# A change to a kernel

A Trainium2 kernel in raw Bass. Each change is traced through the code before it is run; then its result is given, and at the end why.

## The inputs

From the reference program:

~~~python
D_MODEL = 1024
BATCH = 1
SEQ = 1024
DEPTH = 2
DEC_BATCH = 8
DEC_SEQ = 8
PAST_LEN = 1024
PAGE_SIZE = 128
N_SB_LAYERS = (DEPTH + 1) // 2
N_RET_LAYERS = DEPTH // 2
H_A = 8
HD_A = 64
W_A = H_A * HD_A
SB_BIAS_INIT = -6.0
H_B = 4
DK_B = 128
DV_B = 128
F_B = H_B * DK_B
W_B = H_B * DV_B
H_C = 4
DK_C = 256
DV_C = 512
QK_C = H_C * DK_C
W_C = H_C * DV_C
W_EVEN_IN = 4 * W_A + 2 * F_B + 2 * W_B
W_EVEN_MIX = W_A + W_B
W_ODD_IN = 2 * QK_C + 2 * W_C
SPLITS_EVEN = (W_A, 2 * W_A, 3 * W_A, 4 * W_A, 4 * W_A + F_B, 4 * W_A + 2 * F_B, 4 * W_A + 2 * F_B + W_B)
SPLITS_ODD = (QK_C, 2 * QK_C, 2 * QK_C + W_C)
Q_BLOCK = 128
HGRN_CHUNK = 64
RET_CHUNK = 128
ROPE_BASE = 10000.0
NORM_EPS = 1e-6
kernel_name = 'stickbreak_hgrn2_retention_decoder_step'
_drawn_inputs = setup_inputs
def setup_inputs(seed: int = 0) -> dict:
    key = jax.random.key(seed)
    ks = jax.random.split(key, 17)
    f32 = jnp.float32
    n_pages = PAST_LEN // PAGE_SIZE
    n_used = DEC_BATCH * n_pages
    n_pool = (5 * n_used + 3) // 4
    nrm = jax.random.normal
    x_prompt = nrm(ks[0], (BATCH, SEQ, D_MODEL), f32)
    x_sample = nrm(ks[1], (DEC_BATCH, DEC_SEQ, D_MODEL), f32)
    cache_k = nrm(ks[2], (N_SB_LAYERS, n_pool, PAGE_SIZE, H_A, HD_A), f32)
    cache_v = nrm(ks[3], (N_SB_LAYERS, n_pool, PAGE_SIZE, H_A, HD_A), f32)
    page_table = jax.random.permutation(ks[4], n_pool)[:n_used].reshape(DEC_BATCH, n_pages).astype(jnp.int32)
    state_hgrn = 0.5 * nrm(ks[5], (N_SB_LAYERS, DEC_BATCH, H_B, DK_B, DV_B), f32)
    state_ret = 0.5 * nrm(ks[6], (N_RET_LAYERS, DEC_BATCH, H_C, DK_C, DV_C), f32)
    norm_g = 1.0 + 0.1 * nrm(ks[7], (DEPTH, D_MODEL), f32)
    w_in_even = nrm(ks[8], (N_SB_LAYERS, D_MODEL, W_EVEN_IN), f32) * D_MODEL ** -0.5
    w_out_even = nrm(ks[9], (N_SB_LAYERS, W_EVEN_MIX, D_MODEL), f32) * W_EVEN_MIX ** -0.5
    q_norm_g = 1.0 + 0.1 * nrm(ks[10], (N_SB_LAYERS, HD_A), f32)
    k_norm_g = 1.0 + 0.1 * nrm(ks[11], (N_SB_LAYERS, HD_A), f32)
    sb_logit_bias = SB_BIAS_INIT + 0.1 * nrm(ks[16], (N_SB_LAYERS, H_A), f32)
    hgrn_lower_bounds = 0.5 * nrm(ks[12], (N_SB_LAYERS + 1, F_B), f32)
    hgrn_out_norm_g = 1.0 + 0.1 * nrm(ks[13], (N_SB_LAYERS, DV_B), f32)
    w_in_odd = nrm(ks[14], (N_RET_LAYERS, D_MODEL, W_ODD_IN), f32) * D_MODEL ** -0.5
    w_out_odd = nrm(ks[15], (N_RET_LAYERS, W_C, D_MODEL), f32) * W_C ** -0.5
    return {'x_prompt': x_prompt, 'x_sample': x_sample, 'cache_k': cache_k, 'cache_v': cache_v,
            'page_table': page_table, 'state_hgrn': state_hgrn, 'state_ret': state_ret,
            'norm_g': norm_g, 'w_in_even': w_in_even, 'w_out_even': w_out_even,
            'q_norm_g': q_norm_g, 'k_norm_g': k_norm_g, 'sb_logit_bias': sb_logit_bias,
            'hgrn_lower_bounds': hgrn_lower_bounds,
            'hgrn_out_norm_g': hgrn_out_norm_g, 'w_in_odd': w_in_odd, 'w_out_odd': w_out_odd}
def setup_inputs(seed=0):
    import zlib
    import numpy as np
    out = dict(_drawn_inputs(seed))
    spreads = {}
    factors = {'q_norm_g': 64.0, 'sb_logit_bias': 64.0, 'cache_k': 8.0, 'cache_v': 8.0}
    for name, (base, spread) in spreads.items():
        noise = np.random.default_rng([zlib.crc32(name.encode()), seed]).standard_normal(out[name].shape)
        drawn = base * np.exp(spread * noise) if base else spread * noise
        out[name] = __import__('jax').numpy.asarray(drawn.astype(out[name].dtype))
    for name, factor in factors.items():
        out[name] = (out[name] * factor).astype(out[name].dtype)
    return out
~~~

## The kernel

This version passes the check below. Parts that the changes do not touch are left out, as marked.

~~~python
from contextlib import ExitStack, contextmanager
import numpy as np
import concourse.bass as bass
from concourse import mybir
F32 = mybir.dt.float32
F32R = mybir.dt.float32r
I32 = mybir.dt.int32
ACT = mybir.ActivationFunctionType
ALU = mybir.AluOpType
AX_X = mybir.AxisListType.X
P = 128
D = 1024
KD = D // P
TP = 1024
NS, LS = 8, 8
TS = NS * LS
T = TP + TS
NT = TP // P + 1
HA, DA = 8, 64
# ... lines 20 to 22 left out
HC, DK, DV = 4, 256, 512
WC = HC * DV
PAGE = 128
NPAGE = 8
# ... lines 27 to 31 left out
WBLK = 256
# ... lines 33 to 43 left out
def by_head(x):
    full = x.rearrange("f t -> (f t)")
    nr = x.shape[0] // (HC * P)
    prompt = full[0:x.shape[0] * TP].rearrange("(h p c r t) -> h p c r t", p=P, h=HC, r=nr, t=P)
    sample = full[x.shape[0] * TP:].rearrange("(p h r t) -> h p r t", p=P, h=HC, r=nr)
    return prompt, sample
def rows_of(t):
    return P if t < NT - 1 else TS
UNITS = {"norm": NT, "copy": NT, "silu_tm": NT, "silu": 12, "plain": 12, "rotary": 12}
BY_VECTOR = ("norm", "copy", "rotary")
BY_TOKEN = ("norm", "copy", "silu_tm")
NSLOT = 4
NBANK = 6
NSTAGE = 3
def project_in(nc, tag, x_of, gain_dram, weight, segments, consts, qk_gain_dram=None):
    with nc.cleanup_on_exit(), ExitStack() as ctx:
        sb = lambda n, s, d=F32: ctx.enter_context(nc.sbuf_tensor(f"{tag}_{n}", s, d))
        sem = lambda n: nc.alloc_semaphore(f"{tag}_{n}")
# ... lines 62 to 68 stand in the diff
        square = sb("square", [P, D])
        ssum = sb("ssum", [P, NT])
        std = sb("std", [P, NT])
        rstd = sb("rstd", [P, NT])
        gain = sb("gain", [P, KD])
        h_f = sb("h_f", [P, 2, 4, P])
        ident = sb("ident", [P, P])
        eps = sb("eps", [P, 1])
        raw = sb("raw", [P, 2, KD // 2, WBLK])
        w_hi = sb("w_hi", [P, NSLOT, KD, WBLK], F32R)
        w_lo = sb("w_lo", [P, NSLOT, KD, WBLK], F32R)
        stage_tm = sb("stage_tm", [P, NSTAGE, 2 * WBLK])
        if even:
            stage_fm = sb("stage_fm", [P, 2, T])
            qk_gain = sb("qk_gain", [P, 2, DA])
            head_sq = sb("head_sq", [P, 2, 2 * WBLK])
# ... lines 85 to 87 left out
            head_n = sb("head_n", [P, 2, 2 * WBLK])
        else:
            stage_rot = sb("stage_rot", [P, 2, 2, T])
            cos = sb("cos", [P, T])
            sin = sb("sin", [P, T])
# ... lines 93 to 95 left out
        sumsq_done, std_done, rstd_done, xn_done = sem("sumsq"), sem("std"), sem("rstd"), sem("xn")
        turned, gained, hi_done, lo_done = sem("turned"), sem("gained"), sem("hi"), sem("lo")
# ... lines 98 to 104 stand in the diff
        left_fm = [sem("left_fm0"), sem("left_fm1")]
        eps_set = sem("eps_set")
# ... lines 107 to 112 left out
        def starts():
            at = dict(pair=0, unit=0, tm=0, fm=0, norm=0, staged=0)
            for kind, n, place in segments:
# ... lines 116 to 118 left out
                at["tm"] += n * UNITS[kind] * (kind in BY_TOKEN)
# ... lines 120 to 155 left out
        def _(pool):
            pool.sem_inc(w_used, 2)
            with pool.Fori(0, NBLK // NSLOT) as turn_of_slots:
                for slot in range(NSLOT):
                    if slot % 2 == 0:
                        pool.wait_ge(w_used, 2 * turn_of_slots + slot // 2 + 2)
                    for half in range(2):
                        r = raw[:, half, :, :]
                        hi = w_hi[:, slot, half * 4:half * 4 + 4, :]
                        lo = w_lo[:, slot, half * 4:half * 4 + 4, :]
                        pool.wait_ge(raw_in[half], 16 * NSLOT * turn_of_slots + 16 * slot + 16)
                        pool.sem_inc(w_at_hand, 1)
                        nc.gpsimd.tensor_copy(hi, r).then_inc(w_hi_done, 1)
                        pool.wait_ge(w_hi_done, 2 * NSLOT * turn_of_slots + 2 * slot + half + 1)
                        nc.gpsimd.tensor_tensor(lo, r, hi.bitcast(F32), ALU.subtract).then_inc(w_split, 1)
        @block.tensor
        def _(pe):
# ... lines 173 to 182 left out
            def product(out, pairs, opens_pair):
                for j, (stationary, moving) in enumerate(pairs):
# ... lines 185 to 187 left out
                return mm.then_inc(full, 1)
            def parts(h, w):
                return ((h[0], w[0]), (h[0], w[1]), (h[1], w[0]))
            def tiles_of(kind, j):
                if kind in BY_TOKEN:
# ... lines 193 to 195 left out
            def unit(kind, at, it, sub, u):
                pe.wait_ge(free, it * UNITS[kind] + (at["unit"] + u + 1))
# ... lines 198 to 208 stand in the diff
                    g0, gn = GROUPS[g]
                    out = of[:, 0:gn]
                    cols = slice(f * P, f * P + P)
                    ops = [(w, h) for c in range(KD)
                           for h, w in parts((h_hi[:, c, g0:g0 + gn], h_lo[:, c, g0:g0 + gn]),
                                             (w_hi[:, 2 * pair + s, c, cols], w_lo[:, 2 * pair + s, c, cols]))]
                product(out, ops, u == 0)
            pe.sem_inc(free, NBANK)
# ... lines 217 to 220 left out
            early_units = UNITS[first] if first in BY_TOKEN else UNITS[first] // 2
            for t in range(NT):
                transpose_tile(t)
                while early < min(NBANK, early_units) and tiles_of(first, early) <= t - 1:
                    if early == 0:
                        pe.wait_ge(w_split, 4 if first in BY_TOKEN else 2)
# ... lines 227 to 233 stand in the diff
                    pe.wait_ge(free, at["unit"] + NBANK)
                was_by_vector = kind in BY_VECTOR
                with two_by_two(pe, n) as pairs:
                    for it, sub in pairs:
                        for u in range(UNITS[kind]):
                            if kind in BY_TOKEN:
# ... lines 240 to 243 left out
                            if at["pair"] or sub or u >= early:
                                unit(kind, at, it, sub, u)
        @block.scalar
        def _(act):
            for i in range(NSTAGE):
                act.sem_inc(left_tm[i], 16)
            for i in range(2):
                act.sem_inc(left_fm[i], 16)
            def cast_hi(t, k):
                r = rows_of(t)
                act.wait_ge(gained, 2 * t + k + 1)
                nc.scalar.copy(h_hi[:, 4 * k:4 * k + 4, t * P:t * P + r], h_f[:, k, :, 0:r]).then_inc(hi_done, 1)
            def act_unit(kind, place, at, it, sub, u):
                j = u % 6
                r = rows_of(u) if kind in BY_TOKEN else P
                src = bank[(at["unit"] + sub * UNITS[kind] + u) % NBANK]
# ... lines 260 to 269 stand in the diff
                    nc.scalar.activation(head_std[0:r, two, :], head_ss[0:r, two, :], ACT.Sqrt,
                                         bias=eps[0:r, :], scale=1.0 / DA).then_inc(head_std_done, 1)
                    act.wait_ge(staged, it * UNITS[kind] + (at["staged"] + u + 1) + 1)
# ... lines 273 to 279 stand in the diff
                if kind in BY_TOKEN:
                    for s in range(2):
                        act.dma_start(place(u, it * 2 * WBLK + s * WBLK),
                                      stage_tm[0:r, slot, s * WBLK:(s + 1) * WBLK]).then_inc(left_tm[slot], 16)
                s = u // 6
                if kind in ("silu", "plain"):
# ... lines 286 to 289 left out
                    act.wait_ge(full, this)
                    if g == 0:
                        act.wait_ge(left_fm[slot], it * 32 + 16 * ((at["fm"] + row) // 2) + 16)
                    nc.scalar.activation(stage_fm[:, slot, g0:g0 + gn], src[:, 0:gn],
                                         ACT.Silu if kind == "silu" else ACT.Copy).then_inc(free, 1)
                    if g == 2:
                        act.wait_ge(free, this + NBANK)
                        act.dma_start(place(it * 4 + row), stage_fm[:, slot, :]).then_inc(left_fm[slot], 16)
                if kind == "rotary" and j == 5:
# ... lines 299 to 305 left out
                    act.dma_start(sample[head], stage_rot[:, s, :, TP:T]).then_inc(left_fm[s], 16)
# ... lines 307 to 320 left out
            for kind, n, place, at in starts():
                with two_by_two(act, n) as pairs:
                    for it, sub in pairs:
                        for u in range(UNITS[kind]):
                            act_unit(kind, place, at, it, sub, u)
            tm = sum(n * UNITS[k] for k, n, _ in segments if k in BY_TOKEN)
            fm = sum(n * {"silu": 4, "plain": 4, "rotary": 2}.get(k, 0) for k, n, _ in segments)
            for i in range(NSTAGE):
                act.wait_ge(left_tm[i], 32 * (tm // NSTAGE) + 16)
            for i in range(2):
                act.wait_ge(left_fm[i], (16 if even else 48) * (fm // 2) + 16)
        @block.vector
        def _(dve):
# ... lines 334 to 339 stand in the diff
                    dve.wait_ge(turned, 2 * t + k + 1)
                    if t >= 1:
                        dve.wait_ge(lo_done, 2 * t + k - 1)
                        dve.wait_ge(hi_done, 2 * t + k - 1)
                    dve.tensor_tensor(h_f[:, k, :, 0:r], turn[k][:, :, 0:r],
                                      gain[:, 4 * k:4 * k + 4].unsqueeze(2).to_broadcast([P, 4, r]), ALU.mult).then_inc(gained, 1)
                for k in range(2):
                    hi = h_hi[:, 4 * k:4 * k + 4, t * P:t * P + r]
# ... lines 348 to 353 stand in the diff
                r = rows_of(u) if kind in BY_TOKEN else P
                src = bank[(at["unit"] + sub * UNITS[kind] + u) % NBANK]
# ... lines 356 to 361 stand in the diff
                    dve.wait_ge(head_sq_done, nth)
                    dve.tensor_reduce(head_ss[0:r, two, :], heads(head_sq[0:r, two, :]), AX_X, ALU.add).then_inc(head_ss_done, 1)
# ... lines 364 to 366 left out
                    dve.tensor_tensor(heads(head_n[0:r, two, :]), heads(src[0:r, :]),
                                      head_rstd[0:r, two, :].unsqueeze(2).to_broadcast([r, HA, DA]), ALU.mult).then_inc(free, 1)
                    dve.wait_ge(free, this + NBANK)
# ... lines 370 to 372 left out
                elif kind == "copy":
                    dve.wait_ge(full, this)
                    dve.wait_ge(left_tm[slot], slot_left)
                    dve.tensor_copy(stage_tm[0:r, slot, :], src[0:r, :]).then_inc(free, 1)
                elif j % 2 == 1:
# ... lines 378 to 382 left out
                    dve.wait_ge(full, this)
# ... lines 384 to 388 left out
                    dve.wait_ge(free, this + NBANK)
                    if j == 1:
                        dve.wait_ge(left_fm[s], it * 48 + 48 * (at["fm"] // 2) + 16)
                    dve.tensor_tensor(stage_rot[:, s, 0, g0:g0 + gn], rot[:, 0, 0:gn], rot[:, 2, 0:gn], ALU.subtract).then_inc(staged, 1)
                    dve.tensor_tensor(stage_rot[:, s, 1, g0:g0 + gn], rot[:, 3, 0:gn], rot[:, 1, 0:gn], ALU.add).then_inc(staged, 1)
            dve.wait_ge(const_in, NCONST)
            for t in range(NT):
                r = rows_of(t)
# ... lines 397 to 403 left out
                if t >= 1:
                    gain_and_split(t - 1)
# ... lines 406 to 412 stand in the diff
                                dve_unit(kind, at, it, sub, u, norm_segments)
                norm_segments += kind == "norm"
class Pages:
    def __init__(self, nc, ctx, cache_k, cache_v, page_table):
        sb = lambda n, s, d=F32: ctx.enter_context(nc.sbuf_tensor(n, s, d))
# ... lines 418 to 442 left out
def attend_prompt(nc, q_tm, k_tm, v_tm, gate_fm, bias_dram, mix_fm, consts, pages):
    with nc.cleanup_on_exit(), ExitStack() as ctx:
        sb = lambda n, s, d=F32: ctx.enter_context(nc.sbuf_tensor(f"ap_{n}", s, d))
        sem = lambda n: nc.alloc_semaphore(f"ap_{n}")
        NQ = 512
        NZ, NX, ND, NW = 6, 6, 5, 3
# ... lines 449 to 479 left out
        summed, w_done, pv_done = sem("summed"), sem("w"), sem("pv")
# ... lines 481 to 489 left out
        def _(sp):
# ... lines 491 to 493 left out
            for p in range(NPAIR):
                cols = slice(p * P, p * P + P)
# ... lines 496 to 508 left out
        def _(pool):
            with pool.Fori(0, NPAIR) as p:
                for i in range(NSTEP):
                    lo, m = steps[i][3], i % ND
# ... lines 513 to 520 left out
        def _(pe):
# ... lines 522 to 526 left out
            with pe.Fori(0, NPAIR) as p:
# ... lines 528 to 535 left out
                for k in range(-1, NS2 + 2):
                    i = 2 * (k + 1)
                    if i < NSTEP:
                        _, half, kb, lo = steps[i]
                        pe.wait_ge(w_done, NSTEP * p + i + 2)
                        keys, queries = slice(kb * P, kb * P + P), slice(half * NQ + lo, (half + 1) * NQ)
                        for j, (kk, qq) in enumerate(((qk_hi, qk_hi), (qk_hi, qk_lo), (qk_lo, qk_hi))):
                            for e in range(2):
                                rows = slice(DA * e, DA * e + DA)
# ... lines 545 to 552 left out
                    for j in (2 * k - 4, 2 * k - 3):
                        if not 0 <= j < NSTEP:
                            continue
                        e, half, kb, lo = steps[j]
                        rows = slice(DA * e, DA * e + DA)
# ... lines 558 to 562 left out
                    for j in (2 * k - 2, 2 * k - 1):
                        if not 0 <= j < NSTEP:
                            continue
                        lo = steps[j][3]
# ... lines 567 to 578 left out
        def _(act):
# ... lines 580 to 585 left out
            with act.Fori(0, NPAIR) as p:
# ... lines 587 to 592 left out
                def weigh(j):
                    e, _, _, lo = steps[j]
# ... lines 595 to 614 left out
        def _(dve):
# ... lines 616 to 621 left out
            with dve.Fori(0, NPAIR) as p:
# ... lines 623 to 627 left out
                for i in range(4):
                    hi = turned_to(qk_hi, i).bitcast(F32)
# ... lines 630 to 633 left out
                def cap(i):
                    e, _, _, lo = steps[i]
# ... lines 636 to 640 left out
                def drop(j):
                    e, _, _, lo = steps[j]
# ... lines 643 to 654 left out
                def finish(j):
                    e, half, _, _ = steps[j]
                    rows = slice(DA * e, DA * e + DA)
                    cols = slice(half * NQ, half * NQ + NQ)
# ... lines 659 to 672 left out
def attend_samples(nc, q_tm, k_tm, v_tm, gate_fm, bias_dram, mix_fm, consts, pages):
    with nc.cleanup_on_exit(), ExitStack() as ctx:
        sb = lambda n, s, d=F32: ctx.enter_context(nc.sbuf_tensor(f"as_{n}", s, d))
        sem = lambda n: nc.alloc_semaphore(f"as_{n}")
        ps = lambda n, s: ctx.enter_context(nc.psum_tensor(f"as_{n}", s, F32))
        HP = HA // 2
        ROWS, NU = HA * LS, 2 * NPAGE
# ... lines 680 to 691 left out
        gate, mix = sb("gate", [P, HP, TS]), sb("mix", [P, HP, TS])
# ... lines 693 to 739 left out
        def _(pool):
# ... lines 741 to 744 left out
            with pool.Fori(0, NTURN) as it:
                for i in range(2):
                    pool.wait_ge(new_logits, 2 * it + 1)
                    for s in range(2):
                        for e in range(2):
                            rows = slice(DA * e, DA * e + DA)
# ... lines 751 to 955 left out
def hgrn(nc, q_fm, f_fm, v_tm, gate_fm, bounds, out_gain, state_in, state_prompt, state_samples, mix_fm, consts):
    with nc.cleanup_on_exit(), ExitStack() as ctx:
        sb = lambda n, s, d=F32: ctx.enter_context(nc.sbuf_tensor(f"hg_{n}", s, d))
        two = lambda n, s: [sb(f"{n}{i}", s) for i in range(2)]
        sem = lambda n: nc.alloc_semaphore(f"hg_{n}")
        ps = lambda n, s: ctx.enter_context(nc.psum_tensor(f"hg_{n}", s, F32))
        NL, NCH, NG = 7, TP // P, 2
        NSLOT = NL + 2
# ... lines 964 to 988 left out
        on, mix = sb("on", [P, 4 * P]), sb("mix", [P, T])
# ... lines 990 to 1098 left out
        def _(act):
# ... lines 1100 to 1130 left out
            def squares(h, g):
                src, _, tok = outputs_of(g)
# ... lines 1133 to 1136 left out
            def scales(h, g):
                _, ss, tok = outputs_of(g)
# ... lines 1139 to 1173 left out
        def _(dve):
# ... lines 1175 to 1188 left out
            def pick(h, l):
# ... lines 1190 to 1194 left out
                for g in range(NG):
                    ins = dve.copy_predicated(scores[h % 2][:, 4 * g:4 * g + 4, :], mask, sc[2 * (l % 2) + g][:])
# ... lines 1197 to 1209 left out
            def scores_slot(h, l):
# ... lines 1211 to 1216 left out
                if l == 1:
# ... lines 1218 to 1220 left out
                    for bb, tt, n in zip(chunks(b[h]), chunks(tail), (P, LS)):
                        ins = dve.tensor_tensor(tt, bb[:, :, n - 1:].to_broadcast([P, bb.shape[1], n]), bb, ALU.subtract)
# ... lines 1223 to 1230 left out
            def finish(h, g):
                src, _, tok = outputs_of(g)
# ... lines 1233 to 1283 left out
        def _(pe):
            pe.wait_ge(const_in, NCONST)
            def scores_slot(h, l):
# ... lines 1287 to 1295 left out
                for c in range(NCH):
                    tok = slice(c * P, c * P + P)
# ... lines 1298 to 1306 left out
            def rest(h):
# ... lines 1308 to 1344 left out
                for c in range(NCH):
                    tok = slice(c * P, c * P + P)
# ... lines 1347 to 1352 left out
                def sums(g):
                    _, ss, tok = outputs_of(g)
                    pe.wait_ge(sq_done, 3 * h + g + 1)
                    pe.matmul(ss, ones[:], sq[g % 2][:, 0:tok.stop - tok.start], start=True, stop=True).then_inc(sum_done, 1)
# ... lines 1357 to 1379 left out
def project_out_alone(nc, tag, mix_fm, weight, x_of, y_of):
    with nc.cleanup_on_exit(), ExitStack() as ctx:
        sb = lambda n, s, d=F32: ctx.enter_context(nc.sbuf_tensor(f"{tag}_{n}", s, d))
        sem = lambda n: nc.alloc_semaphore(f"{tag}_{n}")
        K, NH = weight.shape[0] // P, D // 512
        NRAW = 4
        bank = [[ctx.enter_context(nc.psum_tensor(f"{tag}_bank{s}{n}", [P, 512], F32)) for n in range(NH)] for s in range(2)]
        raw = sb("raw", [P, NRAW, D])
        w_hi, w_lo = sb("w_hi", [P, K, D], F32R), sb("w_lo", [P, K, D], F32R)
        mix = sb("mix", [P, 2, K, P])
        m_hi, m_lo = sb("m_hi", [P, 2, K, P], F32R), sb("m_lo", [P, 2, K, P], F32R)
        xy = sb("xy", [P, 2, D])
        raw_in = [sem(f"raw{i}") for i in range(NRAW)]
# ... lines 1393 to 1399 stand in the diff
        NTURN = (NT - 1) // 2
        def later(turn):
# ... lines 1402 to 1405 left out
        def _(sp):
            def load(t, slot, r, turn):
                if later(turn):
                    sp.wait_ge(m_split, t - 1)
                sp.dma_start(mix[:, slot, :, 0:r], mix_cols[:, :, bass.ds(t * P, r)]).then_inc(mix_in[slot], 16)
            for c in range(K):
# ... lines 1412 to 1423 left out
        def _(pool):
            def load(t, slot, r, turn):
                if later(turn):
                    pool.wait_ge(y_left[slot], 16 * turn)
                pool.dma_start(xy[0:r, slot, :], x_of(t)).then_inc(x_in[slot], 16)
            for c in range(1, K, 2):
                if c < 4:
                    load(c // 2, c // 2, P, 0)
                r, hi = raw[:, c % NRAW, :], w_hi[:, c, :]
                pool.wait_ge(raw_in[c % NRAW], 16 * (c // NRAW) + 16)
                nc.gpsimd.tensor_copy(hi, r).then_inc(odd_hi, 1)
                pool.wait_ge(odd_hi, c // 2 + 1)
                nc.gpsimd.tensor_tensor(w_lo[:, c, :], r, hi.bitcast(F32), ALU.subtract).then_inc(odd_split, 1)
            with pool.Fori(1, NTURN) as it:
                for slot in range(2):
                    load(2 * it + slot, slot, P, it)
            load(NT - 1, 0, TS, NTURN)
# ... lines 1441 to 1451 stand in the diff
                pe.wait_ge(added, t - 1)
                for c in range(K):
                    mm = chunk(slot, c, r)
                mm.then_inc(full, 1)
            pe.wait_ge(m_split, 2)
            for c in range(K):
                pe.wait_ge(*split_by(c))
                for slot in range(2):
                    mm = chunk(slot, c, P)
                    if c == K - 1:
                        mm.then_inc(full, 1)
# ... lines 1463 to 1467 left out
        def _(act):
            def split_hi(t, slot, r, turn):
                act.wait_ge(mix_in[slot], 16 * turn + 16)
                if later(turn):
                    act.wait_ge(full, t - 1)
                nc.scalar.copy(m_hi[:, slot, :, 0:r], mix[:, slot, :, 0:r]).then_inc(m_hi_done, 1)
            def store(t, slot, r):
                act.wait_ge(added, t + 1)
                act.dma_start(y_of(t), xy[0:r, slot, :]).then_inc(y_left[slot], 16)
            split_hi(0, 0, P, 0)
            split_hi(1, 1, P, 0)
            for c in range(0, K, 2):
                act.wait_ge(raw_in[c % NRAW], 16 * (c // NRAW) + 16)
                nc.scalar.copy(w_hi[:, c, :], raw[:, c % NRAW, :]).then_inc(even_hi, 1)
# ... lines 1482 to 1490 left out
            act.wait_ge(y_left[1], 16 * NTURN)
        @block.vector
# ... lines 1493 to 1506 stand in the diff
            for c in range(0, K, 2):
                dve.wait_ge(even_hi, c // 2 + 1)
                dve.tensor_tensor(w_lo[:, c, :], raw[:, c % NRAW, :], w_hi[:, c, :].bitcast(F32), ALU.subtract).then_inc(even_split, 1)
            with dve.Fori(1, NTURN) as it:
                for slot in range(2):
                    split_lo(2 * it + slot, slot, P)
                    add(2 * it + slot - 2, slot, P, it - 1)
            split_lo(NT - 1, 0, TS)
            add(NT - 3, 0, P, NTURN - 1)
            add(NT - 2, 1, P, NTURN - 1)
            add(NT - 1, 0, TS, NTURN)
# ... lines 1518 to 1520 left out
def retention_out(nc, q_fm, k_fm, v_tm, g_tm, state_in, state_prompt, state_samples, mix_fm, consts, weight, x_of, y_of):
    with nc.cleanup_on_exit(), ExitStack() as ctx:
        sb = lambda n, s, d=F32: ctx.enter_context(nc.sbuf_tensor(f"rt_{n}", s, d))
        sem = lambda n: nc.alloc_semaphore(f"rt_{n}")
        ps = lambda n, s: ctx.enter_context(nc.psum_tensor(f"rt_{n}", s, F32))
        NCH, J, R = TP // P, DK // P, DV // P
        NGRP, SEQS = 2, NS // 2
        ROWS = SEQS * LS
        NSTEP = HC * NCH
        NQ, NV = 3, 3
# ... lines 1531 to 1535 left out
        tr = ps("tr", [P, R, P])
        yp = [ps("y0", [P, 512]), ps("y1", [P, 512])]
# ... lines 1538 to 1542 left out
        eps, pick = sb("eps", [P, 1]), sb("pick", [P, ROWS])
# ... lines 1544 to 1552 left out
        state = sb("state", [P, J, DV])
        s0 = [sb(f"s0{i}", [P, J, DV]) for i in range(SEQS)]
        s1 = [sb(f"s1{i}", [P, J, DV]) for i in range(2)]
# ... lines 1556 to 1562 stand in the diff
        y_r, raw_r = y[:].bitcast(F32R), raw[:].bitcast(F32R)
        vs_hi, vs_lo = (raw_r[0:TS, r:r + 2, :].rearrange("t a n -> t (a n)").rearrange("t (h n) -> t h n", h=HC) for r in (0, 2))
        raw_of = lambda h: raw if h else y[:, 3:3 + R, :]
# ... lines 1566 to 1571 left out
        raw_in, y_in = [sem(f"raw_in{i}") for i in range(R)], [sem(f"y_in{t}") for t in range(NT)]
# ... lines 1573 to 1577 left out
        kt_done, kd_rounded, kd_split = sem("kt"), sem("kd_rounded"), sem("kd_split")
        v_rounded, v_split, qd_done = sem("v_rounded"), sem("v_split"), sem("qd")
        o_done, u_done, us_done = sem("o"), sem("u"), sem("us")
# ... lines 1581 to 1587 stand in the diff
        (q_cols, q_cols_s), (k_cols, k_cols_s) = by_head(q_fm), by_head(k_fm)
        v_rows, g_rows = (t.rearrange("t (h n) -> t h n", n=DV) for t in (v_tm, g_tm))
        w_rows = weight.rearrange("(c p) n -> p c n", p=P)
# ... lines 1591 to 1596 left out
        unit_of = {x: m for m, x in enumerate(units)}
        outs = [(n // NCH, t) for n in range(NSTEP) for t in ((6, NT - 1) if n % NCH == 6 else (n % NCH,))]
        out_of = {x: i for i, x in enumerate(outs)}
# ... lines 1600 to 1609 left out
        def stack_rows(seq, part):
            at = seq % SEQS * ROWS + part * LS
            return slice(at, at + LS)
        def parts_of(m):
            kind, n = units[m]
# ... lines 1615 to 1621 stand in the diff
                h, c = divmod(n, NCH)
                for dst, src in ((q, q_cols), (k, k_cols)):
                    sp.dma_start(dst[:, n % NQ], src[h, :, c]).then_inc(qk_in[n % NQ], 16)
# ... lines 1625 to 1633 left out
            def load_gs(h, grp):
                at = TP + grp * ROWS
                for s in range(SEQS):
                    sp.dma_start(g_s[s * ROWS:(s + 1) * ROWS, grp, :], g_rows[at:at + ROWS, h]).then_inc(gs_in[grp], 16)
            def load_raw(h):
                for r in range(R):
                    sp.dma_start(raw_of(h)[:, r, :], w_rows[:, h * R + r, :]).then_inc(raw_in[r], 16)
            def load_y(t):
                sp.dma_start(y[0:rows_of(t), t, :], x_of(t)).then_inc(y_in[t], 16)
            load_qk(0)
            load_v(0)
            for dst, src in ((q_s, q_cols_s), (k_s, k_cols_s)):
                sp.dma_start(dst, src.rearrange("h p j t -> p h j t")).then_inc(smp_qk, 16)
            sp.dma_start(v_s[:], v_rows[TP:T]).then_inc(smp_v, 16)
# ... lines 1648 to 1709 left out
        def _(pool):
# ... lines 1711 to 1714 left out
            def stack_keys(seq):
                rows, grp = slice(seq * LS, seq * LS + LS), seq // SEQS
# ... lines 1717 to 1746 left out
        def _(pe):
# ... lines 1748 to 1761 left out
            def turn_out(m):
                pe.wait_ge(gated, m + 1)
                if m:
                    pe.wait_ge(m_split, m)
                for r in range(R):
                    part = og[:, m % 2, r * P:r * P + P]
                    if units[m][0] == "step":
                        mm = pe.transpose(tr[:, r, :], part, ident[:])
                    else:
                        mm = pe.matmul(tr[:, r, 0:ROWS], part, pick[:], start=(r == 0), stop=True, skip_group_check=True)
                mm.then_inc(tr_done, 1)
            def sample_outputs(h, grp):
# ... lines 1774 to 1777 left out
                rows, out = slice(grp * ROWS, (grp + 1) * ROWS), o[m % 2]
                for s in range(SEQS):
                    pe.matmul(out[s * ROWS:(s + 1) * ROWS, :], scm_s[rows, h, rows], v_s[rows, h], start=True, stop=False,
                              skip_group_check=True, tile_position=(grp * ROWS, s * ROWS))
                for j in range(J):
                    for s in range(SEQS):
                        mm = pe.matmul(out[s * ROWS:(s + 1) * ROWS, :], qd_s[:, h, j, rows], s0[s][:, j], start=False,
# ... lines 1785 to 1794 stand in the diff
                        pe.wait_ge(added, 2 * (n_out - 1) + half + 1)
                    else:
                        pe.wait_ge(first_ks, HC)
# ... lines 1798 to 1806 stand in the diff
            pe.wait_ge(table_in, NTABLE)
            scores(0)
# ... lines 1809 to 1819 left out
            for n in range(NSTEP):
# ... lines 1821 to 1854 left out
                grp, rows = c // SEQS, slice(c % SEQS * ROWS, c % SEQS * ROWS + 3 * LS)
# ... lines 1856 to 1870 left out
        def _(act):
# ... lines 1872 to 1900 left out
            def round_mix(m):
# ... lines 1902 to 1906 left out
                hi, _, src = parts_of(m)
# ... lines 1908 to 1917 left out
            def stack(seq):
                rows, grp = slice(seq * LS, seq * LS + LS), seq // SEQS
# ... lines 1920 to 1925 left out
            for h in range(HC):
                act.wait_ge(first_kt, HC)
                src = yp[h // 2][0:TS, h % 2 * DK:(h % 2 + 1) * DK].rearrange("t (j n) -> t j n", j=J)
# ... lines 1929 to 1952 left out
        def _(dve):
            nc.vector.memset(eps[:], EPS).then_inc(eps_set, 1)
            def prepare(n):
# ... lines 1956 to 1961 left out
                dve.scalar_tensor_tensor(kd_lo[:, n % 2], kt, k_dec[:, h:h + 1], kd_hi[:, n % 2].bitcast(F32),
                                         ALU.mult, ALU.subtract).then_inc(kd_split, 1)
                dve.wait_ge(scm_rounded, n + 1)
                dve.tensor_tensor(scm_lo[:, n % 2], scm[:, n % 2], scm_hi[:, n % 2].bitcast(F32), ALU.subtract).then_inc(scm_split, 1)
# ... lines 1966 to 1975 left out
            def split_mix(m):
                hi, lo, src = parts_of(m)
                dve.wait_ge(m_rounded, m + 1)
                dve.tensor_tensor(lo, src, hi.bitcast(F32), ALU.subtract).then_inc(m_split, 1)
            def split_weights(h):
                for r in range(0, R, 2):
                    dve.wait_ge(w_rounded, R * h + r + 1)
                    dve.tensor_tensor(w_lo[:, r, :], raw_of(h)[:, r, :], w_hi[:, r, :].bitcast(F32), ALU.subtract).then_inc(w_split_d, 1)
            def add(h, t):
                rows = rows_of(t)
                if h == 0:
                    dve.wait_ge(y_in[t], 16)
                for half in range(2):
                    cols = slice(half * 512, half * 512 + 512)
# ... lines 1990 to 1995 stand in the diff
            dve.wait_ge(table_s_in, 16)
            dve.wait_ge(first_sc, 1)
            dve.tensor_tensor(scm_s[:], u[0][0:TS, 0:HC * TS].rearrange("t (h s) -> t h s", h=HC), decay_s, ALU.mult).then_inc(first_scm, 1)
            for h in range(HC):
                src = yp[h // 2][0:TS, h % 2 * DK:(h % 2 + 1) * DK].rearrange("t (j n) -> t j n", j=J)
                dve.wait_ge(first_ks_hi, HC)
                dve.scalar_tensor_tensor(ks_lo[:, h], src, k_dec_s[:, h:h + 1], ks_hi[:, h].bitcast(F32),
                                         ALU.mult, ALU.subtract).then_inc(first_ks, 1)
            dve.wait_ge(first_vs_hi, 1)
            dve.tensor_tensor(vs_lo, v_s[:], vs_hi.bitcast(F32), ALU.subtract).then_inc(first_vs, 1)
            prepare(1)
            for n in range(NSTEP):
# ... lines 2008 to 2010 left out
                for j in range(J):
# ... lines 2012 to 2014 left out
                    else:
                        dve.wait_ge(state_done, J * (n - 1) + j + 1)
                        dve.scalar_tensor_tensor(state[:, j], state[:, j], gamma[h] ** P, u[j][:], ALU.mult, ALU.add).then_inc(state_done, 1)
# ... lines 2018 to 2030 left out
                for j in range(J):
                    dve.wait_ge(us_done, J * n + j + 1)
                    dve.scalar_tensor_tensor(s1[n % 2][:, j], s0[c % SEQS][:, j], gamma[h] ** LS, u[j][:], ALU.mult, ALU.add).then_inc(s1_done, 1)
# ... lines 2034 to 2056 left out
def shape_tables():
# ... lines 2058 to 2087 left out
    rows = lambda x, n=P: np.broadcast_to(x, (n, *x.shape)).reshape(n, -1)
# ... lines 2089 to 2154 left out
~~~

## The check

Each version is built for the chip and then run in the instruction-level simulator with its race detector on. The run must end, and the outputs must be finite and agree with the reference within bounds. A version can fail by a data race, a semaphore race, a deadlock, NaN or inf, wrong values, a read of memory that it has not written, or a refusal by the build. The simulator fills memory that was never written with NaN and refuses most reads of bytes that still belong to an earlier tile.

## Change 1, to the kernel above

~~~diff
--- before.py
+++ after.py
@@ -62,7 +62,7 @@
         even = tag == "even"
         bank = [ctx.enter_context(nc.psum_tensor(f"{tag}_bank{i}", [P, 512], F32)) for i in range(NBANK)]
         turn = [ctx.enter_context(nc.psum_tensor(f"{tag}_turn{i}", [P, 4, P], F32)) for i in range(2)]
-        h_hi = sb("h_hi", [P, KD, T], F32R)
+        h_hi = sb("h_hi", [P, KD, T + TS], F32R)
         h_lo = sb("h_lo", [P, KD, T], F32R)
         x_in = sb("x_in", [P, 2, D])
         x_n = sb("x_n", [P, 2, D])
@@ -98,7 +98,7 @@
         raw_in = [sem("raw0"), sem("raw1")]
         w_hi_done, w_split, w_used = sem("w_hi"), sem("w_split"), sem("w_used")
         w_at_hand = sem("w_at_hand")
-        full = sem("full")
+        full, lowered, folded = sem("full"), sem("lowered"), sem("folded")
         free = sem("free")
         staged = sem("staged")
         left_tm = [sem(f"left_tm{i}") for i in range(NSTAGE)]
@@ -198,11 +198,14 @@
                 of = bank[(at["unit"] + sub * UNITS[kind] + u) % NBANK]
                 pair = (at["pair"] + sub) % 2
                 if kind in BY_TOKEN:
-                    tok = slice(u * P, u * P + rows_of(u))
-                    out = of[0:rows_of(u), :].rearrange("t (s n) -> t s n", s=2)
+                    tok = slice(u * P, u * P + P)
+                    out = of.rearrange("t (s n) -> t s n", s=2)
                     ws = slice(2 * pair, 2 * pair + 2)
-                    ops = [(h, w) for c in range(KD)
-                           for h, w in parts((h_hi[:, c, tok], h_lo[:, c, tok]), (w_hi[:, ws, c, :], w_lo[:, ws, c, :]))]
+                    if u < NT - 1:
+                        ops = [(h, w) for c in range(KD)
+                               for h, w in parts((h_hi[:, c, tok], h_lo[:, c, tok]), (w_hi[:, ws, c, :], w_lo[:, ws, c, :]))]
+                    else:
+                        ops = [(h_hi[:, c, tok], w[:, ws, c, :]) for c in range(KD) for w in (w_hi, w_lo)]
                 else:
                     s, j = divmod(u, 6)
                     g, f = (j // 2, j % 2) if kind == "rotary" else (j % 3, j // 3)
@@ -227,7 +230,7 @@
                     pe.wait_ge(lo_done, 2 * tiles_of(first, early))
                     unit(first, first_at, 0, 0, early)
                     early += 1
-            pe.wait_ge(lo_done, 2 * NT)
+            pe.wait_ge(lo_done, 2 * NT + 2)
             was_by_vector = True
             for kind, n, _, at in starts():
                 if (kind in BY_VECTOR) != was_by_vector:
@@ -260,10 +263,11 @@
                 this = it * UNITS[kind] + (at["unit"] + u + 1)
                 slot = u % NSTAGE
                 slot_left = it * (32 * UNITS[kind] // NSTAGE) + 32 * ((at["tm"] + u) // NSTAGE) + 16
+                ready = (full, this) if u < NT - 1 or kind not in BY_TOKEN else (folded, it + (at["tm"] // NT + sub + 1) + 1)
                 if kind == "norm":
                     nth = it * UNITS[kind] + (at["norm"] + u + 1)
                     two = (at["norm"] + u) % 2
-                    act.wait_ge(full, this)
+                    act.wait_ge(*ready)
                     act.wait_ge(head_ss_done, nth)
                     nc.scalar.activation(head_sq[0:r, two, :], src[0:r, :], ACT.Square).then_inc(head_sq_done, 1)
                     act.wait_ge(head_ss_done, nth + 2)
@@ -273,7 +277,7 @@
                 elif kind == "copy":
                     act.wait_ge(free, this + NBANK)
                 elif kind == "silu_tm":
-                    act.wait_ge(full, this)
+                    act.wait_ge(*ready)
                     act.wait_ge(left_tm[slot], slot_left)
                     nc.scalar.activation(stage_tm[0:r, slot, :], src[0:r, :], ACT.Silu).then_inc(free, 1)
                     act.wait_ge(free, this + NBANK)
@@ -334,6 +338,7 @@
             nc.vector.memset(eps[:], EPS).then_inc(eps_set, 1)
             dve.sem_inc(head_ss_done, 2)
             dve.sem_inc(staged, 1)
+            dve.sem_inc(folded, 1)
             def gain_and_split(t):
                 r = rows_of(t)
                 for k in range(2):
@@ -348,6 +353,8 @@
                     dve.wait_ge(hi_done, 2 * t + k + 1)
                     dve.tensor_tensor(h_lo[:, 4 * k:4 * k + 4, t * P:t * P + r], h_f[:, k, :, 0:r],
                                       hi.bitcast(F32), ALU.subtract).then_inc(lo_done, 1)
+                    if t == NT - 1:
+                        dve.tensor_tensor(h_hi[:, 4 * k:4 * k + 4, T:T + TS], h_f[:, k, :, 0:r], hi.bitcast(F32), ALU.subtract).then_inc(lo_done, 1)
             heads = lambda x: x.rearrange("p (h d) -> p h d", d=DA)
             def dve_unit(kind, at, it, sub, u, norm_segments):
                 s, j = divmod(u, 6)
@@ -356,6 +363,15 @@
                 this = it * UNITS[kind] + (at["unit"] + u + 1)
                 slot = u % NSTAGE
                 slot_left = it * (32 * UNITS[kind] // NSTAGE) + 32 * ((at["tm"] + u) // NSTAGE) + 16
+                if kind in BY_TOKEN and u == NT - 1:
+                    dve.wait_ge(full, this)
+                    dve.wait_ge(folded, it + (at["tm"] // NT + sub + 1))
+                    dve.tensor_copy(square[0:TS, 0:2 * WBLK], src[TS:P, :]).then_inc(lowered, 1)
+                    dve.wait_ge(lowered, it + (at["tm"] // NT + sub + 1))
+                    dve.tensor_tensor(src[0:TS, :], src[0:TS, :], square[0:TS, 0:2 * WBLK], ALU.add).then_inc(folded, 1)
+                    dve.wait_ge(folded, it + (at["tm"] // NT + sub + 1) + 1)
+                if kind == "silu_tm":
+                    return
                 if kind == "norm":
                     nth = it * UNITS[kind] + (at["norm"] + u + 1)
                     two = (at["norm"] + u) % 2
@@ -406,7 +422,7 @@
             gain_and_split(NT - 1)
             norm_segments = 0
             for kind, n, _, at in starts():
-                if kind in BY_VECTOR:
+                if kind in BY_VECTOR or kind in BY_TOKEN:
                     with two_by_two(dve, n) as pairs:
                         for it, sub in pairs:
                             for u in range(UNITS[kind]):
@@ -1393,7 +1409,7 @@
         mix_in, x_in, y_left = ([sem(f"{n}{i}") for i in range(2)] for n in ("mix", "x", "left"))
         even_hi, even_split, odd_hi, odd_split = sem("even_hi"), sem("even_split"), sem("odd_hi"), sem("odd_split")
         m_hi_done, m_split = sem("m_hi"), sem("m_split")
-        full, added = sem("full"), sem("added")
+        full, added, summed = sem("full"), sem("added"), sem("summed")
         block = ctx.enter_context(nc.Block())
         w_rows = weight.rearrange("(c p) n -> p c n", p=P)
         mix_cols = mix_fm.rearrange("(c p) t -> p c t", p=P)
@@ -1441,11 +1457,12 @@
         @block.tensor
         def _(pe):
             def chunk(slot, c, r):
-                hi, lo = m_hi[:, slot, c, 0:r], m_lo[:, slot, c, 0:r]
-                for j, (m, w) in enumerate(((hi, w_hi), (hi, w_lo), (lo, w_hi))):
+                hi, lo = m_hi[:, slot, c, :], m_lo[:, slot, c, :]
+                ops = ((hi, w_hi), (hi, w_lo), (lo, w_hi)) if r == P else ((hi, w_hi), (hi, w_lo))
+                for j, (m, w) in enumerate(ops):
                     for n in range(NH):
-                        mm = pe.matmul(bank[slot][n][0:r, :], m, w[:, c, n * 512:n * 512 + 512],
-                                       start=(c == 0 and j == 0), stop=(c == K - 1 and j == 2))
+                        mm = pe.matmul(bank[slot][n][:], m, w[:, c, n * 512:n * 512 + 512],
+                                       start=(c == 0 and j == 0), stop=(c == K - 1 and j == len(ops) - 1))
                 return mm
             def product(t, slot, r):
                 pe.wait_ge(m_split, t + 1)
@@ -1493,14 +1510,19 @@
         def _(dve):
             def split_lo(t, slot, r):
                 hi = m_hi[:, slot, :, 0:r]
+                lo = m_lo[:, slot, :, :] if r == P else m_hi[:, slot, :, r:2 * r]
                 dve.wait_ge(m_hi_done, t + 1)
-                dve.tensor_tensor(m_lo[:, slot, :, 0:r], mix[:, slot, :, 0:r], hi.bitcast(F32), ALU.subtract).then_inc(m_split, 1)
+                dve.tensor_tensor(lo, mix[:, slot, :, 0:r], hi.bitcast(F32), ALU.subtract).then_inc(m_split, 1)
             def add(t, slot, r, turn):
                 dve.wait_ge(full, t + 1)
                 dve.wait_ge(x_in[slot], 16 * turn + 16)
                 for n in range(NH):
                     cols = slice(n * 512, n * 512 + 512)
                     ins = dve.tensor_tensor(xy[0:r, slot, cols], bank[slot][n][0:r, :], xy[0:r, slot, cols], ALU.add)
+                    if r < P:
+                        ins.then_inc(summed, 1)
+                        dve.wait_ge(summed, n + 1)
+                        ins = dve.tensor_tensor(xy[0:r, slot, cols], bank[slot][n][r:2 * r, :], xy[0:r, slot, cols], ALU.add)
                 ins.then_inc(added, 1)
             split_lo(0, 0, P)
             split_lo(1, 1, P)
@@ -1556,7 +1578,7 @@
         ss, rs = sb("ss", [P, 2]), sb("rs", [P, 2])
         og = sb("og", [P, 2, DV])
         m_hi, m_lo = sb("m_hi", [P, 2, R, P], F32R), sb("m_lo", [P, 2, R, P], F32R)
-        ms_hi, ms_lo = sb("ms_hi", [P, R, TS], F32R), sb("ms_lo", [P, R, TS], F32R)
+        ms = sb("ms", [P, R, 2 * TS], F32R)
         raw = sb("raw", [P, R, D])
         w_hi, w_lo = sb("w_hi", [P, R, D], F32R), sb("w_lo", [P, R, D], F32R)
         y = sb("y", [P, NT, D])
@@ -1581,7 +1603,7 @@
         sq_done, ln_done, rs_done, gated, state_done, s1_done = (sem(n) for n in ("sq", "ln", "rs", "gated", "state", "s1"))
         tr_done, m_rounded, m_split = sem("tr"), sem("m_rounded"), sem("m_split")
         w_rounded, w_split_d, w_split_p, w_used = sem("w_rounded"), sem("w_split_d"), sem("w_split_p"), sem("w_used")
-        full, added = sem("full"), sem("added")
+        full, added, summed = sem("full"), sem("added"), sem("summed")
         s1_left = [sem(f"s1_left{i}") for i in range(2)]
         state_left, y_left = sem("state_left"), sem("y_left")
         block = ctx.enter_context(nc.Block())
@@ -1615,7 +1637,8 @@
             if kind == "step":
                 return m_hi[:, n % 2], m_lo[:, n % 2], tr[:]
             cols = slice(n % NGRP * ROWS, (n % NGRP + 1) * ROWS)
-            return ms_hi[:, :, cols], ms_lo[:, :, cols], tr[:, :, 0:ROWS]
+            lo_cols = slice(TS + cols.start, TS + cols.stop)
+            return ms[:, :, cols], ms[:, :, lo_cols], tr[:, :, 0:ROWS]
         @block.sync
         def _(sp):
             def load_qk(n):
@@ -1785,10 +1808,14 @@
                                        stop=(j == J - 1), skip_group_check=True, tile_position=(0, s * ROWS))
                 mm.then_inc(o_done, 1)
             def product_out(h, t):
-                n_out, rows = out_of[h, t], rows_of(t)
+                n_out = out_of[h, t]
                 m = unit_of["step", h * NCH + t] if t < NCH else unit_of["samples", h * NGRP + 1]
                 pe.wait_ge(m_split, m + 1)
-                hi, lo = (m_hi[:, t % 2], m_lo[:, t % 2]) if t < NCH else (ms_hi[:], ms_lo[:])
+                if t < NCH:
+                    hi, lo = m_hi[:, t % 2], m_lo[:, t % 2]
+                    ops = ((hi, w_hi), (hi, w_lo), (lo, w_hi))
+                else:
+                    ops = ((ms, w_hi), (ms, w_lo))
                 for half in range(2):
                     cols = slice(half * 512, half * 512 + 512)
                     if n_out:
@@ -1798,9 +1825,9 @@
                     for r in range(R):
                         if half == 0 and t == 0:
                             pe.wait_ge(w_split_p if r % 2 else w_split_d, R // 2 * h + r // 2 + 1)
-                        for j, (a, b) in enumerate(((hi, w_hi), (hi, w_lo), (lo, w_hi))):
-                            mm = pe.matmul(yp[half][0:rows, :], a[:, r, :], b[:, r, cols], start=(r == 0 and j == 0),
-                                           stop=(r == R - 1 and j == 2))
+                        for j, (a, b) in enumerate(ops):
+                            mm = pe.matmul(yp[half][:], a[:, r, :], b[:, r, cols], start=(r == 0 and j == 0),
+                                           stop=(r == R - 1 and j == len(ops) - 1))
                         if half == 1 and t == NCH - 1 and r < R - 1:
                             mm.then_inc(w_used, 1)
                     mm.then_inc(full, 1)
@@ -1990,6 +2017,9 @@
                     dve.wait_ge(full, 2 * out_of[h, t] + half + 1)
                     if h:
                         dve.wait_ge(added, 2 * out_of[h - 1, t] + half + 1)
+                    if t == NT - 1:
+                        dve.tensor_tensor(y[0:rows, t, cols], yp[half][rows:2 * rows, :], y[0:rows, t, cols], ALU.add).then_inc(summed, 1)
+                        dve.wait_ge(summed, 2 * h + half + 1)
                     dve.tensor_tensor(y[0:rows, t, cols], yp[half][0:rows, :], y[0:rows, t, cols], ALU.add).then_inc(added, 1)
             dve.wait_ge(table_in, NTABLE)
             prepare(0)
~~~

### Trace

1. The diff, in order.
   - `h_hi` grows to `[P, KD, T + TS]`, 1152 columns.
   - Semaphores `lowered` and `folded` are new in `project_in`.
   - PE token units: the stationary is always 128 columns. The last tile (u = 8) uses `h_hi` only, against `w_hi` and `w_lo`, and fills all 128 rows of the bank.
   - PE waits for `lo_done` at 2 * NT + 2 = 20.
   - ACT: `ready` picks `full` or `folded`, and is used in `norm` and `silu_tm`.
   - DVE: one initial `folded` increment, extra writes of `h_hi[..., T:T+TS]`, a fold through `square` at u = 8, a return for `silu_tm`, and a wider segment test.
   - `project_out_alone`: new `summed`; the last tile's low part goes to `m_hi[:, slot, :, 64:128]`, and two adds run per half.
   - `retention_out`: `ms_hi`/`ms_lo` become `ms` `[P, R, 128]`; new `summed`; `product_out` uses two operand pairs for samples; `add` gains one instruction.

2. Is the wide slice in bounds and written? For u = 8, `tok` is 1024:1152, exactly the new width. Columns 1024:1088 are ACT's high part. Columns 1088:1152 are written by the added `tensor_tensor`, for k = 0 and k = 1, from `h_f` minus `hi`. The DVE has already waited for `hi_done` there. No later tile overwrites `h_f`. Growth is 256 bytes per partition.

3. Does `lo_done` still count correctly? Tiles 0..7 give 16. Tile 8 gives 2 per k, so 20 in all. PE's final wait is 20. Early units run only while `tiles_of(first, early) <= t - 1`, at most 7, so they wait for at most 14, before the extra increments. The waits `2 * t + k - 1` reach at most 16 at t = 8, k = 1. Those increments come before tile 8's own. This closes.

4. Is the product right? Rows 0:64 hold high * (w_hi + w_lo), and rows 64:128 hold low * (w_hi + w_lo). Their sum is the old three-term sum plus the tiny low * low term. `product` receives one operand list, 16 matmuls of 512 output columns in one bank. The values hold once the fold is done.

5. Is the fold legal for VectorE? `tensor_copy(square[0:TS, ...], src[TS:P, :])` reads PSUM from partition 64 and writes SBUF at 0. The add takes `src` from PSUM and `square` from SBUF, so only one tensor input is in PSUM, as the Trainium skill's PSUM page requires. The output is fp32. The wait on `lowered` stands between the write of `square` and its read, and the wait on `folded` before the copy guards reuse of `square`.

6. What does `it` count? The definition of `two_by_two` is left out, but its users fix it.
   - The output is placed at `place(u, it * 2 * WBLK + s * WBLK)`, with no `sub`.
   - The bank count is `this = it * UNITS[kind] + (at["unit"] + u + 1)`, also without `sub`; PE's `free` wait has the same form.
   - Apart from the new `folded` and `lowered` thresholds, only the static selectors, `sub * UNITS[kind]` for the bank and `(at["pair"] + sub) % 2` for the weight pair, add `sub`.
   If `it` left out `sub`, two successive pairs would store to the same columns. They would also wait for the same counts while using different banks. So `it` is already the index of the pair within its segment: 0, 1, 2, 3 with `sub` 0, 1, 0, 1.

7. Fold counts for `it` = 0, `sub` = 0. Take B = `at["tm"] // NT`, the token pairs of earlier segments; `at["tm"]` grows by n * 9, so B is exact. `folded` stands at 1 + B, the 1 from `dve.sem_inc(folded, 1)`. The DVE waits for 0 + B + 0 + 1 and goes on. `lowered` becomes B + 1, and its wait is for B + 1. The add raises `folded` to B + 2, and both the closing DVE wait and ACT's `ready` ask for B + 2. This agrees.

8. The even projection: W_A, F_B and W_B are 512, one 2 * WBLK = 512 column pair each. If each split is its own segment, as `norm_segments` suggests for q and k, n = 1, `sub` is always 0, and step 7 covers each pair. The segment list is left out. Within a pair, ACT reads the last bank only after `folded`, and PE reuses it only after the consumer's `free`.

9. The odd projection: W_C is 2048, so v (`copy`) and the gate (`silu_tm`) have 2048 / 512 = 4 pairs each. Follow the first token segment to `it` = 1, `sub` = 1, u = 8. One fold of this segment is done, so `folded` is B + 2. The DVE executes `dve.wait_ge(folded, it + (at["tm"] // NT + sub + 1))`, that is 1 + B + 1 + 1 = B + 3. Who can supply the missing increment? The printed increments are the initial one and the fold's own `.then_inc(folded, 1)`. The latter stands behind this wait on the same queue. The value stays at B + 2.

10. Could another reading of `it` save the count? If `it` were the even base 0, 0, 2, 2, then `it + sub` would be right, but step 6 excludes it: the stores would cover columns 0:512 twice and never 512:1024, which the passing version cannot do. For the last pair, `it` = 3, `sub` = 1, the formula gives B + 5 where B + 4 is the pre-fold value. `sub` is counted twice on every odd pair. The `lowered` wait has the same surplus: B + 3 where B + 2 would be reached.

11. What follows from the stuck wait? For `copy`, the DVE never frees this bank. ACT stands at `act.wait_ge(free, this + NBANK)`. PE runs a few units ahead, then blocks on `free`. For `silu_tm`, ACT's `ready` asks for `folded` B + 4 and gets B + 2. All three stop for ever, whatever the schedule.

12. `project_out_alone`: `split_lo(8)` writes `m_hi[:, 0, :, 64:128]` after `m_hi_done` 9, behind ACT's wait for `full` 7, so tile 6's reads are over. PE waits for `m_split` 9. In `add`, each half waits for `summed` n + 1 before the second add reads `xy`. One input is in PSUM, the other in SBUF. This is sound.

13. `retention_out`: group 0 has columns 0:32 and 64:96, group 1 has 32:64 and 96:128. Together they fill `ms`, and `product_out` waits for the second group's `m_split`. `summed` rises twice per head, matching `2 * h + half + 1`. PSUM rows 64:128 are now written by the 128-column stationary. Nothing fails here, and the odd projection hangs first.

14. Weighing. The operands, the bounds and the fold order hold. The certain fault is the doubled `sub` in the `folded` and `lowered` thresholds, met at the second pair of a four-pair token segment. It depends on no timing and gives no value before the stop. The forecast is a deadlock on the DVE in the odd projection, with ACT and PE held behind it.

Verdict before the run: it deadlocks (chance of passing: 4 in 100).

### Result

The version deadlocked.

~~~text
DeadlockException: Deadlock detected!
simulate(): machine quiescent with 42 timeline(s) still parked — deadlock:
  core 0 I-11565: parked on SemWait { wait: SyncWait { sync_type: semaphore, id: 120, ant_name: Some("odd_free"), wait_mode: sem_ge_reg, wait_value: None, wait_reg: Some("PE_tmp_11562") }, receive_overhead_ns: 29 }
  c
~~~

## Trying a fix

Step 9 found it. The message, cut after its first entry, shows the PE parked on `odd_free`, the block on `free` of step 11, behind the DVE's `folded` wait for B + 3 where B + 2 stands. The thresholds must count `it` alone, in `lowered` and in ACT's `ready` too.

~~~diff
--- before.py
+++ after.py
@@ -264,5 +264,5 @@
                 slot = u % NSTAGE
                 slot_left = it * (32 * UNITS[kind] // NSTAGE) + 32 * ((at["tm"] + u) // NSTAGE) + 16
-                ready = (full, this) if u < NT - 1 or kind not in BY_TOKEN else (folded, it + (at["tm"] // NT + sub + 1) + 1)
+                ready = (full, this) if u < NT - 1 or kind not in BY_TOKEN else (folded, it + (at["tm"] // NT + 1) + 1)
                 if kind == "norm":
                     nth = it * UNITS[kind] + (at["norm"] + u + 1)
@@ -366,9 +366,9 @@
                 if kind in BY_TOKEN and u == NT - 1:
                     dve.wait_ge(full, this)
-                    dve.wait_ge(folded, it + (at["tm"] // NT + sub + 1))
+                    dve.wait_ge(folded, it + (at["tm"] // NT + 1))
                     dve.tensor_copy(square[0:TS, 0:2 * WBLK], src[TS:P, :]).then_inc(lowered, 1)
-                    dve.wait_ge(lowered, it + (at["tm"] // NT + sub + 1))
+                    dve.wait_ge(lowered, it + (at["tm"] // NT + 1))
                     dve.tensor_tensor(src[0:TS, :], src[0:TS, :], square[0:TS, 0:2 * WBLK], ALU.add).then_inc(folded, 1)
-                    dve.wait_ge(folded, it + (at["tm"] // NT + sub + 1) + 1)
+                    dve.wait_ge(folded, it + (at["tm"] // NT + 1) + 1)
                 if kind == "silu_tm":
                     return
~~~

Before fold number B + it, counted from 0, `folded` stands at B + it + 1; each fold then raises it by one and `lowered` reaches B + it + 1, so all four patched waits are met exactly, also at `sub` = 1. No memory is added. The risk is a fault that the stop hid: a race in the odd projection, or the `ms` and `summed` code of `retention_out`, whose printed counts agree but whose guards are partly left out. Chance of passing: 88 in 100.

The patched version passed the check.

The pass confirms the four thresholds together; no run tested the hunk in `ready` alone, and the patched version was not run on a chip. The printed entry of the message names only the PE's wait on `odd_free`; that the DVE's `folded` wait lies behind it follows from step 9's count. The patch cures the fault: every fold keeps its order, and neither overlap nor any part of the change is given up.

## Why change 1 failed

A wait must ask for a count that takes in the event it waits for, and that can be reached without an increment that stands behind the wait. On odd pairs the `folded` and `lowered` thresholds asked for one more than that. The count to use comes from the code: the users of `two_by_two` printed in step 6 show that `it` already includes the odd pair, and `sub` belongs only in static selectors. Before the change these units waited on `full`, `free` and the staging counts, whose thresholds use `it` alone, and no fold existed. A chip would hang too (not run); the Trainium skill's page on debugging hangs names unsatisfiable semaphore waits as a cause.

The trace in hindsight. The forecast of a deadlock was right, by the true cause. Steps 6, 9 and 10 decided it, and they hold. The definition of `two_by_two` is left out, but the pass of the patched version bears out the reading of `it`.

Step 2 is false in "Growth is 256 bytes per partition": `h_hi` gains KD * TS = 8 * 64 fp32 values, 2048 bytes. The verdict does not depend on it.

Step 8 rested on the left-out segment list. The `odd_` name in the message fits its claim that the even projection gets through. The patched version keeps the wide slices, the fold and the changes of steps 12 and 13, so the check accepts them.

To carry over. When new semaphore waits are added inside a loop that yields both a running index and a static parity, compare their thresholds with the existing ones and count increments at the first odd trip. Trips with parity 0 cannot reveal a parity counted twice.
